# A change to a kernel

A Trainium2 kernel in raw Bass. Each change is traced through the code before it is run; then its result is given, and at the end why.

## The inputs

From the reference program:

~~~python
D_MODEL = 1024
BATCH = 1
SEQ = 1024
DEPTH = 1
CHUNK = 64
PLE_DIM = 256
HEAD_DIM = 64
SWA_HEADS = 8
SWA_KV_HEADS = 2
SWA_GROUP = SWA_HEADS // SWA_KV_HEADS
WINDOW = 128
SWA_BLOCK = WINDOW
FOX_HEADS = 8
FOX_BLOCK = 128
D_FF = 4 * D_MODEL
N_BRANCH = 2
RMS_EPS = 1e-6
SWA_Q = SWA_HEADS * HEAD_DIM
SWA_KV = SWA_KV_HEADS * HEAD_DIM
FOX_W = FOX_HEADS * HEAD_DIM
GATE_W = N_BRANCH * D_MODEL
SPLIT_POINTS = tuple(np.cumsum([SWA_Q, SWA_KV, SWA_KV, FOX_W, FOX_W, FOX_W, FOX_HEADS]).tolist())
D_IN = SPLIT_POINTS[-1] + GATE_W
N_MIXERS = 2
N_POOL_LAYERS = (DEPTH + N_MIXERS - 1) // N_MIXERS
N_GLA_LAYERS = DEPTH // N_MIXERS
POOL_WIDTH = D_MODEL
POOL_WINDOWS = (2, 4, 8, 16)
POOL_GROUPS = len(POOL_WINDOWS)
POOL_GROUP_DIM = POOL_WIDTH // POOL_GROUPS
GLA_HEADS = 4
GLA_KEY_WIDTH = D_MODEL // 2
GLA_VALUE_WIDTH = D_MODEL
GLA_HEAD_K = GLA_KEY_WIDTH // GLA_HEADS
GLA_HEAD_V = GLA_VALUE_WIDTH // GLA_HEADS
GLA_GATE_RANK = 16
GLA_GATE_NORMALIZER = 16.0
def setup_inputs(seed=0):
    out = dict(first_inputs(seed))
    for name, value in second_inputs(seed + 1).items():
        if name != "x":
            out[name + "_2"] = value
    return out
def setup_inputs(seed=0):
    import zlib
    import numpy as np
    out = dict(_drawn_inputs(seed))
    spreads = {}
    factors = {'g_mix': 7.282,
     'swa_sinks': 8.0,
     'g_mlp': 3.03,
     'g_ple': 8.0,
     'norm_w_2': 4.33,
     'pool_group_b_2': 5.348,
     'final_norm_w_2': 2.831}
    for name, (base, spread) in spreads.items():
        noise = np.random.default_rng([zlib.crc32(name.encode()), seed]).standard_normal(out[name].shape)
        drawn = base * np.exp(spread * noise) if base else spread * noise
        out[name] = __import__('jax').numpy.asarray(drawn.astype(out[name].dtype))
    for name, factor in factors.items():
        out[name] = (out[name] * factor).astype(out[name].dtype)
    return out
~~~

## The kernel

This version passes the check below. Parts that the changes do not touch are left out, as marked.

~~~python
from contextlib import ExitStack
import numpy as np
import concourse.bass as bass
from concourse import mybir
F32 = mybir.dt.float32
F32R = mybir.dt.float32r
ALU = mybir.AluOpType
ACT = mybir.ActivationFunctionType
AX_X = mybir.AxisListType.X
P = 128
D = 1024
NT = 8
EPS = 1e-6
FAR = 3e38
class Queue:
    def __init__(self, sem):
        self.sem, self.count, self.ops, self.met = sem, 0, [], {}
    def wait(self, *marks):
        for m in marks:
            if m is None:
                continue
            if isinstance(m, list):
                self.wait(*m)
            elif self.met.get(id(m[0]), 0) < m[1]:
                self.met[id(m[0])] = m[1]
                self.ops.append((None, m[0], m[1]))
    def do(self, fn, *marks, signal=True):
        self.wait(*marks)
        if not signal:
            self.ops.append((fn, None, 0))
            return None
        self.count += 1
        self.ops.append((fn, self.sem, 1))
        return (self.sem, self.count)
    def run(self, eng):
        for fn, sem, n in self.ops:
            if fn is None:
                eng.wait_ge(sem, n)
            elif sem is None:
                fn(eng)
            else:
                fn(eng).then_inc(sem, n)
class DmaSem:
    def __init__(self, sem):
        self.sem, self.count = sem, 0
def build(nc, A, out):
    ctx = ExitStack()
    with ctx:
        def new_sem(name):
            return ctx.enter_context(nc.semaphore(name))
# ... lines 51 to 53 left out
        def at(name, off, shape, dt=F32):
            n = int(np.prod(shape[1:])) * 4
# ... lines 56 to 64 stand in the diff
        INV = at("INV", o, [P, 4, 16])
        o += 256
# ... lines 67 to 70 left out
        OH = o
        H = at("H", OH, [P, NT, D])
        OU = OH + 32 * K
        UH = at("UH", OU, [P, NT, D], F32R)
        UL = at("UL", OU + 32 * K, [P, NT, D], F32R)
        OX = OU + 64 * K
        ident, causal, tri, ones = (CST[:, i, :] for i in range(4))
        PS = ctx.enter_context(nc.psum_tensor("PS", [P, 8, 512], F32))
        pe, act, dve, pool, sp = (Queue(new_sem(f"done_{n}")) for n in ("pe", "act", "dve", "pool", "sp"))
        def dma(dst, src, ds, *marks):
            sp.wait(*marks)
            ds.count += 16
            sp.ops.append((lambda e: e.dma_start(dst, src), ds.sem, 16))
            return (ds.sem, ds.count)
        def dsem(name):
            return DmaSem(new_sem(name))
        small_at = [0]
        def small(n):
            a = small_at[0]
            small_at[0] += n
            assert small_at[0] <= 256
            return SM[:, a:a + n]
        x_v = A["x"].rearrange("b (t p) d -> p (b t) d", p=P)
# ... lines 94 to 110 left out
        loads = []
# ... lines 112 to 117 left out
        def load_k4(w, r0, nk, c0):
            src = w[r0:r0 + nk * P, c0:c0 + 256].rearrange("(k p) c -> p k c", p=P)
            return load([(lambda s: s[:, 0:nk * 256].rearrange("p (k c) -> p k c", k=nk), src)], nk * 256)
        class Slab:
            def __init__(self, idx, per, width):
                self.idx, self.per, self.width = idx, per, width
# ... lines 124 to 130 stand in the diff
            return Slab([load_k2(w, r0 + 256 * j, c0) for j in range(nk // 2)], 2, 512)
        def slab256(w, r0, c0, nk=8):
# ... lines 133 to 145 left out
        S_qa = slab512(w_in, 0, 0)
# ... lines 147 to 157 left out
        S_pg = [slab512(w_pg, 0, 512 * j) for j in range(2)]
        S_pi = []
# ... lines 160 to 187 stand in the diff
            for n, (k, g) in enumerate(steps):
                last_use[k] = n
            ends = [None] * len(groups)
            of_load = {}
            for slab in release:
                for k in ks:
                    ld = slab.load_of(k)
                    of_load[ld] = max(of_load.get(ld, 0), last_use[k])
            for n, (k, g) in enumerate(steps):
                o_ap, b, operands = groups[g]
                (sh, sl), (mh, ml), marks = operands(k)
                first, last = k == ks[0], k == ks[-1]
                if first:
                    pe.wait(freed[b])
                pe.wait(marks)
                pe.do(lambda e, o_ap=o_ap, sh=sh, mh=mh, first=first: e.matmul(o_ap, sh, mh, start=first, stop=False),
                      signal=False)
                pe.do(lambda e, o_ap=o_ap, sh=sh, ml=ml: e.matmul(o_ap, sh, ml, start=False, stop=False), signal=False)
                out_of = [ld for ld, m in of_load.items() if m == n]
                mark = pe.do(lambda e, o_ap=o_ap, sl=sl, mh=mh, last=last:
                             e.matmul(o_ap, sl, mh, start=False, stop=last), signal=last or bool(out_of))
# ... lines 209 to 215 stand in the diff
        u_ready = [None] * NT
        def by_columns(slab, j, half, b, hi=None, lo=None, ready=None, kin=None):
            hi, lo, ready = hi or UH, lo or UL, ready or u_ready
            t0, t1 = 512 * half, 512 * half + 512
            def operands(k):
                r = ready(k, half) if callable(ready) else ready[4 * half:4 * half + 4]
                return slab.at(k, 128 * j, 128 * j + 128), (hi[:, k, t0:t1], lo[:, k, t0:t1]), \
                    [split_done[slab.load_of(k)], r]
            return (bank(b), b, operands)
        def by_tokens(slab, t, b, c0=0, c1=512, hi=None, lo=None, ready=None, o_ap=None):
            hi, lo = hi or UH, lo or UL
            def operands(k):
                r = ready(k, t) if callable(ready) else (ready or u_ready)[t]
# ... lines 229 to 242 stand in the diff
            return dve.do(lambda e: e.scalar_tensor_tensor(out=XS[i][:, :], in0=src, scalar=rst[:, t:t + 1], in1=gain,
                                                           op0=ALU.mult, op1=ALU.mult), r, a, gain_ready)
        def to_u(t, xs_mark, *marks):
            i = t % 2
            for q in range(2):
                b, = banks(1)
                pe.wait(freed[b], xs_mark, c_ready)
                for k in range(4):
                    m = pe.do(lambda e, k=k, q=q, b=b: e.transpose(
                        PS[:, b, P * k:P * k + P], XS[i][:, P * (4 * q + k):P * (4 * q + k) + P], ident),
                              signal=(k == 3))
                xs_read[i] = m
                src = PS[:, b, :].rearrange("p (k c) -> p k c", k=4)
                hi, lo = (v[:, 4 * q:4 * q + 4, P * t:P * t + P] for v in (UH, UL))
                a = act.do(lambda e, src=src, hi=hi: e.activation(hi, src, ACT.Copy), m, *marks)
                freed[b] = u_ready[t] = dve.do(lambda e, src=src, hi=hi, lo=lo: e.tensor_tensor(
                    lo, src, hi.bitcast(F32), ALU.subtract), a, *marks)
        x_ds = [dsem(f"x{t}") for t in range(NT)]
        c_ds = dsem("consts")
# ... lines 262 to 272 stand in the diff
        dma(bf, row("b_forget"), sc_ds)
        dma(snk, row("swa_sinks"), sc_ds)
# ... lines 275 to 286 stand in the diff
        KD = at("KD", OX + 16 * K, [P, 2, D])
# ... lines 288 to 293 stand in the diff
                bs = banks(4)
                gr = [(j, h) for h in range(2) for j in (j0, j0 + 1)]
                ends = products([by_columns(slab, j, h, bs[n]) for n, (j, h) in enumerate(gr)], range(8), "seq",
                                release=[slab] if j0 else ())
                for n, (j, h) in enumerate(gr):
                    freed[bs[n]] = done[j, h] = act.do(
# ... lines 300 to 306 stand in the diff
        ends = products([by_columns(S_ms, 0, h, bs[h]) for h in range(2)], range(8))
        kd_done = []
# ... lines 309 to 317 left out
        bs = banks(4)
        va_done, f_done = {}, {}
# ... lines 320 to 341 left out
        gst_ds = [dsem("gst0"), dsem("gst1")]
        gate_stored = {}
        stored = [None, None]
        n_st = 0
        last_gate = None
        for s in range(4):
            for j0 in (0, 2):
                bs = banks(4)
                gr = [(j, h) for j in (j0, j0 + 1) for h in range(2)]
                ends = products([by_columns(S_gt[s], j, h, bs[n]) for n, (j, h) in enumerate(gr)], range(8), "kout",
                                release=[S_gt[s]] if j0 else ())
                last_gate = ends[-1]
                for n, (j, h) in enumerate(gr):
# ... lines 355 to 372 stand in the diff
        free_u = last_gate
        bias_ready = dma(BIAS[:, :, :], A["c_bias"], dsem("bias"), free_u)
        def turn_probs(src_blocks, src_mark, b_of):
            got = []
            for q0 in range(0, len(src_blocks), 4):
                blk = src_blocks[q0:q0 + 4]
                b = b_of(q0 // 4)
                pe.wait(freed[b], src_mark)
# ... lines 381 to 388 left out
                if q is act:
                    freed[b] = q.do(lambda e, dst=dst, b=b, w=w: e.activation(dst, PS[:, b, 0:w], ACT.Copy), m, pt_read[i], xs_read)
                else:
# ... lines 392 to 426 stand in the diff
            s0 = P * (n - 1) if n else 0
            sb = 2 * (i % 2)
            pe.wait(freed[sb], freed[sb + 1], kd_done, [qa_done[j, n // 4] for j in range(4)])
            for a in range(4):
                h = 4 * g + a
                r = slice(64 * (h % 2), 64 * (h % 2) + 64)
# ... lines 433 to 468 stand in the diff
            nk = 2 if n else 1
            _, rden, got = stage[i]
            b = 6 + i % 2
            pe.wait(freed[b], [m for _, m in got], [va_done[t] for t in range(max(n - 1, 0), n + 1)])
            for a in range(4):
                for k in range(nk):
# ... lines 475 to 477 left out
                    m = pe.do(lambda e, a=a, k=k, pi=pi, blk=blk, tile=tile: e.matmul(
                        PS[:, b, 64 * a:64 * a + 64], PT[pi][:, blk % 4, :], VA[:, tile, 64 * g:64 * g + 64],
# ... lines 480 to 494 stand in the diff
            if LAGT <= i < len(units) + LAGT:
# ... lines 496 to 503 stand in the diff
            for q in range(2):
                b = bb[q]
                pe.wait(freed[b], c_done, c_ready)
                for k in range(4):
                    col = C3[:, 4 * q + k, h:h + 1]
# ... lines 509 to 523 stand in the diff
            n = P * (t + 1)
            r = slice(64 * (h % 2), 64 * (h % 2) + 64)
            sb = 2 * (i % 2)
            pe.wait(freed[sb], freed[sb + 1], [qb_done[h // 2, x] for x in range(2)], [kb_done[h // 2, x] for x in range(2)])
            for c0 in range(0, n, 512):
                c1 = min(n, c0 + 512)
                m = pe.do(lambda e, c0=c0, c1=c1: e.matmul(PS[:, sb + c0 // 512, 0:c1 - c0], QB[r, h // 2, P * t:P * t + P],
# ... lines 531 to 561 stand in the diff
            got, rden = fst[i]
            b = 6 + i % 2
            pe.wait(freed[b], [m for _, m in got], [vb_done[k] for k in range(t + 1)])
            for k in range(t + 1):
                pi = got[k // 4][0]
                m = pe.do(lambda e, k=k, pi=pi: e.matmul(PS[:, b, 0:64], PT[pi][:, k % 4, :], VB[:, k, 64 * h:64 * h + 64],
# ... lines 568 to 585 stand in the diff
        turn[0] = 0
        pe_mark = (pe.sem, pe.count)
        ot_ready = {}
        ot_end = None
        for src, hi, lo, done, br in ((OA, OAH, OAL, [oa_done[14], oa_done[15]], 0), (OB, OBH, OBL, [attn_end], 1)):
            for j in range(4):
                for hf in range(2):
                    b, = banks(1)
                    pe.wait(freed[b], done)
# ... lines 595 to 602 left out
        Y = [at(f"Y{i}", OX + 40 * K + 4096 * i, [P, 2, 512]) for i in range(2)]
        g_in_ds = [dsem("g_in0"), dsem("g_in1")]
# ... lines 605 to 642 left out
        h_done = {}
# ... lines 644 to 667 left out
        xs_m, u_free = {}, {}
        def norm_mlp(t, end):
            u_free[t] = end
            if t >= 2:
# ... lines 672 to 687 stand in the diff
        r_read, n_r = [y_end, y_end], [0]
        hid_ready, hid_free = {}, [y_end]
        PST = at("PST", OX + 40 * K, [P, NT, 256])
        p_in = dma(PST[:, :, :], p_v, dsem("p_in"), mix_ready[7, 0], mix_ready[7, 1])
        def squared_relu(j, hf, b, end):
            i = n_r[0] % 2
            n_r[0] += 1
            d = slice(512 * hf, 512 * hf + 512)
            freed[b] = m = dve.do(lambda e: e.tensor_scalar(R[i][:, :], bank(b), 0.0, None, ALU.max), end, r_read[i],
                                  g_read, y_read)
            a = act.do(lambda e: e.activation(HH[:, j, d], R[i][:, :], ACT.Square), m, hid_free)
            s = pool.do(lambda e: e.tensor_tensor(R2[i][:, :], R[i][:, :], R[i][:, :], ALU.mult), m, r_read[i])
            hid_ready[j, hf] = r_read[i] = dve.do(lambda e: e.tensor_tensor(
                HL[:, j, d], R2[i][:, :], HH[:, j, d].bitcast(F32), ALU.subtract), a, s, hid_free)
        last_f1 = None
        gbp_ready = None
        ff2_end = {}
        def norm_ple(t, end):
            u_free[t] = last_f1
# ... lines 707 to 723 stand in the diff
                for t0 in (0, 4):
                    bs = banks(4)
                    op = lambda t, b: by_tokens(s2, t, b, hi=HH, lo=HL, ready=lambda k, t: hid_ready[k, t // 4])
                    rel = [s2] if t0 else ()
# ... lines 728 to 739 left out
                    end = (pe.sem, pe.count)
            hid_free[0] = end
        ff_end = (pe.sem, pe.count)
# ... lines 743 to 745 left out
        for j in range(2):
            for hf in range(2):
                b, = banks(1)
                pe.wait(freed[b], p_in)
# ... lines 750 to 769 left out
        proj_end = (pe.sem, pe.count)
# ... lines 771 to 773 left out
        gb2_ready = dma(GB2[:, :], row("norm_w_2"), dsem("gain2"), proj_end)
        sg_read, n_sg = [proj_end] * 4, [0]
        h2_ds = [dsem(f"h2_{t}") for t in range(NT)]
        h2_stored, h_read = {}, {}
        def ple(t, c, b, end):
# ... lines 779 to 789 stand in the diff
            m = dve.do(lambda e: e.scalar_tensor_tensor(out=H[:, t, :], in0=H[:, t, :], scalar=rst[:, t:t + 1],
                                                        in1=GB[:, :], op0=ALU.mult, op1=ALU.mult), r, a, gbf_ready)
# ... lines 792 to 794 left out
        for c in range(2):
            for t0 in (0, 4):
                bs = banks(4)
                for n in range(4):
                    t = t0 + n
                    end, = products([by_tokens(S_pg[c], t, bs[n])], range(8), "seq",
                                    release=[S_pg[c]] if t == NT - 1 else ())
                    u_free[t] = end
                    ple(t, c, bs[n], end)
                    if c:
# ... lines 805 to 811 stand in the diff
        PLH, PLL = (at(f"PL{n}", OX + 32 * K + 8 * K * i, [P, 2, D], F32R) for i, n in enumerate("HL"))
        W0, W1 = (at(f"WN{i}", OX + 48 * K + 4160 * i, [P, 1040]) for i in range(2))
        h_free = [h2_stored[t] for t in range(NT)] + [h_read[7]]
# ... lines 815 to 820 left out
        def pooled(g, j, bs, ends):
# ... lines 822 to 841 left out
            pl_ready[j] = w_free[0] = dve.do(lambda e: e.tensor_tensor(PLL[:, j, :], dst[:, 16:1040],
                                                                       PLH[:, j, :].bitcast(F32), ALU.subtract), a, pl_free)
# ... lines 844 to 852 stand in the diff
            tile = 2 * g + j
# ... lines 854 to 856 left out
            freed[b] = m = dve.do(lambda e: e.scalar_tensor_tensor(out=y, in0=bank(b), scalar=pgb[:, tile:tile + 1], in1=y,
# ... lines 858 to 887 stand in the diff
            bs = banks(4)
# ... lines 889 to 898 left out
        out_ds = [dsem(f"out{i}") for i in range(4)]
# ... lines 900 to 931 left out
        sp.wait(*out_done)
# ... lines 933 to 985 left out
~~~

## The check

Each version is built for the chip and then run in the instruction-level simulator with its race detector on. The run must end, and the outputs must be finite and agree with the reference within bounds. A version can fail by a data race, a semaphore race, a deadlock, NaN or inf, wrong values, a read of memory that it has not written, or a refusal by the build. The simulator fills memory that was never written with NaN and refuses most reads of bytes that still belong to an earlier tile.

## Change 1, to the kernel above

~~~diff
--- before.py
+++ after.py
@@ -56,9 +56,10 @@
             assert off + n <= SIZE, (name, off, n)
             return nc.alloc_sbuf_tensor_at(name, list(shape), dt, offset=ARENA0 + off)
         K = 1024
-        RAW = at("RAW", 0, [P, 4, 1024])
-        RH = at("RH", 16 * K, [P, 4, 1024], F32R)
-        RL = at("RL", 32 * K, [P, 4, 1024], F32R)
+        NRAW, NRING = 2, 5
+        RAW = at("RAW", 0, [P, NRAW, 1024])
+        RH = at("RH", 8 * K, [P, NRING, 1024], F32R)
+        RL = at("RL", 28 * K, [P, NRING, 1024], F32R)
         o = 48 * K
         CST = at("CST", o, [P, 4, 128])
         o += 2048
@@ -124,7 +125,7 @@
             def load_of(self, k):
                 return self.idx[k // self.per]
             def at(self, k, c0, c1):
-                s = self.load_of(k) % 4
+                s = self.load_of(k) % NRING
                 a = (k % self.per) * self.width
                 return RH[:, s, a + c0:a + c1], RL[:, s, a + c0:a + c1]
         def slab512(w, r0, c0, nk=8):
@@ -160,28 +161,37 @@
         for g in range(4):
             S_pi.append((slab256(w_pi, 0, 256 * g), slab256(w_pi, 0, D + 256 * g), slab256(w_gr, 256 * g, 0, 2)))
         S_po = [slab512(w_po, 0, 512 * j) for j in range(2)]
-        raw_ds = [dsem(f"raw{i}") for i in range(4)]
+        raw_ds = [dsem(f"raw{i}") for i in range(NRAW)]
         landed, split_done = {}, {}
         def fetch(i):
             if i >= len(loads):
                 return
             for view, src in loads[i][0]:
-                landed[i] = dma(view(RAW[:, i % 4, :]), src, raw_ds[i % 4], split_done.get(i - 4))
+                landed[i] = dma(view(RAW[:, i % NRAW, :]), src, raw_ds[i % NRAW], split_done.get(i - NRAW))
         def split(i, released=None):
             if i >= len(loads):
                 return
-            n, s = loads[i][1], i % 4
-            m = act.do(lambda e: e.activation(RH[:, s, 0:n], RAW[:, s, 0:n], ACT.Copy), landed[i], released)
-            split_done[i] = dve.do(lambda e: e.tensor_tensor(RL[:, s, 0:n], RAW[:, s, 0:n], RH[:, s, 0:n].bitcast(F32),
+            n, s, r = loads[i][1], i % NRING, i % NRAW
+            m = act.do(lambda e: e.activation(RH[:, s, 0:n], RAW[:, r, 0:n], ACT.Copy), landed[i], released)
+            split_done[i] = dve.do(lambda e: e.tensor_tensor(RL[:, s, 0:n], RAW[:, r, 0:n], RH[:, s, 0:n].bitcast(F32),
                                                              ALU.subtract), m, released)
-            fetch(i + 4)
+            fetch(i + NRAW)
+        late_splits = []
+        def flush_splits():
+            for i, mark in late_splits:
+                split(i, mark)
+            late_splits.clear()
         freed = [None] * 8
-        turn = [0]
+        turn, held = [0], []
         def banks(n):
-            got = [(turn[0] + j) % 8 for j in range(n)]
-            turn[0] = (turn[0] + n) % 8
+            got = []
+            while len(got) < n:
+                if turn[0] not in held:
+                    got.append(turn[0])
+                turn[0] = (turn[0] + 1) % 8
             return got
-        def products(groups, ks, order="kout", release=()):
+        def products(groups, ks, order="kout", release=(), between=None):
+            flush_splits()
             last_use = {}
             steps = [(k, g) for k in ks for g in range(len(groups))] if order == "kout" else \
                 [(k, g) for g in range(len(groups)) for k in ks]
@@ -209,7 +219,12 @@
                 if last:
                     ends[g] = mark
                 for ld in sorted(out_of):
-                    split(ld + 4, mark)
+                    if n == len(steps) - 1:
+                        late_splits.append((ld + NRING, mark))
+                    else:
+                        split(ld + NRING, mark)
+                if between and k in between and g == len(groups) - 1:
+                    between[k]()
             return ends
         def bank(b, n=512):
             return PS[:, b, 0:n]
@@ -229,14 +244,14 @@
                 return (hi[:, k, P * t:P * t + P], lo[:, k, P * t:P * t + P]), slab.at(k, c0, c1), \
                     [split_done[slab.load_of(k)], r]
             return (bank(b, c1 - c0) if o_ap is None else o_ap, b, operands)
-        ssq, rms, rst = small(NT), small(NT), small(NT)
+        ssq, rms, rst, mhalf = small(NT), small(NT), small(NT), small(1)
+        mhalf_done = pool.do(lambda e: e.memset(mhalf, -0.5))
         XS = [at(f"XS{i}", OX + 48 * K + 4096 * i, [P, D]) for i in range(2)]
         xs_read = [None, None]
         def rstd(t, src, scratch, *marks):
             a = act.do(lambda e: e.activation(scratch, src, ACT.Square, accum_out=ssq[:, t:t + 1]), *marks)
-            b = dve.do(lambda e: e.tensor_scalar(rms[:, t:t + 1], ssq[:, t:t + 1], 1.0 / D, EPS, ALU.mult, ALU.add), a)
-            c = act.do(lambda e: e.activation(rms[:, t:t + 1], rms[:, t:t + 1], ACT.Sqrt), b)
-            return a, dve.do(lambda e: e.reciprocal(rst[:, t:t + 1], rms[:, t:t + 1]), c)
+            b = pool.do(lambda e: e.tensor_scalar(rms[:, t:t + 1], ssq[:, t:t + 1], 1.0 / D, EPS, ALU.mult, ALU.add), a)
+            return a, pool.do(lambda e: e.tensor_tensor(rst[:, t:t + 1], rms[:, t:t + 1], mhalf, ALU.pow), b, mhalf_done)
         def norm(t, src, gain, gain_ready, *marks):
             i = t % 2
             a, r = rstd(t, src, XS[i][:, :], xs_read[i], *marks)
@@ -262,11 +277,14 @@
         g_ds, sc_ds = dsem("gain"), dsem("small_consts")
         x_in = [dma(H[:, 0, :], x_v[:, 0, :], x_ds[0])]
         gb_ready = dma(GB[:, :], row("g_mix"), g_ds)
+        x_in.append(dma(H[:, 1, :], x_v[:, 1, :], x_ds[1]))
         c_ready = dma(CST[:, :, :], A["c_mats"].rearrange("i p c -> p i c"), c_ds)
-        for t in range(1, NT):
+        for t in (2, 3):
             x_in.append(dma(H[:, t, :], x_v[:, t, :], x_ds[t]))
-            if t % 2:
-                fetch(t // 2)
+        fetch(0)
+        fetch(1)
+        for t in range(4, NT):
+            x_in.append(dma(H[:, t, :], x_v[:, t, :], x_ds[t]))
         bf, snk = small(8), small(8)
         pgb, psc = small(8), small(8)
         dma(INV[:, :, :], A["c_inv"], sc_ds)
@@ -275,12 +293,13 @@
         dma(pgb, A["pool_group_b_2"], sc_ds)
         sc_ready = dma(psc, A["pool_scale_2"], sc_ds)
         xs_m = {}
-        for t in range(NT):
+        def first_norm(t):
             xs_m[t] = norm(t, H[:, t, :], GB[:, :], gb_ready, x_in[t])
             to_u(t, xs_m[t])
-            if t % 2:
-                split(t // 2)
-        x_read = xs_m[NT - 1]
+        for t in range(4):
+            first_norm(t)
+            if t:
+                split(t - 1)
         QB = at("QB", OH, [P, 4, D])
         KB = at("KB", OH + 16 * K, [P, 4, D])
         QA = at("QA", OX, [P, 4, D])
@@ -288,6 +307,17 @@
         VB = at("VB", OX + 24 * K, [P, NT, 512])
         VA = at("VA", OX + 40 * K, [P, NT, P])
         GST = [at(f"GST{i}", OX + 44 * K + 2048 * i, [P, 512]) for i in range(2)]
+        def first_half_first(slab, between, evac):
+            for hf in range(2):
+                bs = banks(4)
+                held[:] = bs
+                ends = products([by_columns(slab, j, hf, bs[j]) for j in range(4)], range(8), "kout",
+                                release=[slab] if hf else (), between=None if hf else between)
+                held.clear()
+                for j in range(4):
+                    evac(j, hf, bs[j], ends[j])
+                if not hf:
+                    turn[0] = (bs[0] + 4) % 8
         def heads(slab, dst, scale, *marks):
             done = {}
             for j0 in (0, 2):
@@ -300,7 +330,17 @@
                         lambda e, b=bs[n], j=j, h=h: e.activation(dst[:, j, 512 * h:512 * h + 512], bank(b), ACT.Copy,
                                                                   scale=scale), ends[n], *marks)
             return done
-        qa_done = heads(S_qa, QA, 0.125)
+        qa_done = {}
+        def qa_evac(j, h, b, end):
+            freed[b] = qa_done[j, h] = act.do(lambda e: e.activation(QA[:, j, 512 * h:512 * h + 512], bank(b), ACT.Copy,
+                                                                     scale=0.125), end)
+        def late_first(t):
+            def f():
+                first_norm(t)
+                split(t - 1)
+            return f
+        first_half_first(S_qa, {2 * t - 8: late_first(t) for t in range(4, NT)}, qa_evac)
+        x_read = xs_m[NT - 1]
         F = small(64)
         F3 = F.rearrange("p (t h) -> p t h", t=NT)
         bs = banks(2)
@@ -355,18 +395,16 @@
                     i = n_st % 2
                     n_st += 1
                     g = GST[i][:, :]
-                    freed[bs[n]] = m = act.do(lambda e, g=g, b=bs[n]: e.activation(g, bank(b), ACT.Exp, scale=-1.0),
+                    freed[bs[n]] = m = act.do(lambda e, g=g, b=bs[n]: e.activation(g, bank(b), ACT.Sigmoid),
                                               ends[n], stored[i])
-                    m = dve.do(lambda e, g=g: e.tensor_scalar(g, g, 1.0, None, ALU.add), m)
-                    m = dve.do(lambda e, g=g: e.reciprocal(g, g), m)
                     gate_stored[4 * s + j, h] = stored[i] = dma(gates_d[4 * s + j, :, 512 * h:512 * h + 512], g,
                                                                 gst_ds[i], m)
         OA = at("OA", OU, [P, NT, 512])
         OB = at("OB", OU + 16 * K, [P, NT, 512])
         T = [at(f"T{i}", OU + 32 * K + 4096 * i, [P, D]) for i in range(2)]
-        E = [at(f"E{i}", OU + 40 * K + 4096 * i, [P, D]) for i in range(2)]
-        BIAS = at("BIAS", OU + 48 * K, [P, 8, 256])
-        NC = [at(f"NC{i}", OU + 48 * K + 8192 * i, [P, 2, D]) for i in range(2)]
+        E = [at(f"E{i}", OU + 40 * K + 4096 * i, [P, D]) for i in range(4)]
+        BIAS = at("BIAS", OU + 56 * K, [P, 8, 256])
+        NC = [at(f"NC{i}", OU + 56 * K + 4096 * i, [P, D]) for i in range(2)]
         PT = [at(f"PT{i}", OX + 48 * K + 2048 * i, [P, 4, P]) for i in range(4)]
         pt_read = [None] * 4
         n_pt = [0]
@@ -392,35 +430,38 @@
                     freed[b] = q.do(lambda e, dst=dst, b=b, w=w: e.tensor_copy(dst, PS[:, b, 0:w]), m, pt_read[i], xs_read)
                 got.append((i, freed[b]))
             return got
-        FT = at("FT", OU + 56 * K, [P, 6, 64])
-        fa, fe, fw, fl, fm, LF = (FT[:, i, :] for i in range(6))
         C = small(64)
-        fd = [f_done[t] for t in range(NT)]
-        m1 = dve.do(lambda e: e.tensor_scalar(fm, F, 0.0, None, ALU.min), fd, free_u)
-        m2 = dve.do(lambda e: e.tensor_scalar(fa, F, -1.0, None, ALU.mult), fd)
-        m2 = dve.do(lambda e: e.tensor_tensor(fa, F, fa, ALU.min), m2)
-        m3 = act.do(lambda e: e.activation(fe, fa, ACT.Exp), m2)
-        m4 = dve.do(lambda e: e.tensor_scalar(fw, fe, 1.0, None, ALU.add), m3)
-        m5 = act.do(lambda e: e.activation(fl, fw, ACT.Ln), m4)
-        m6 = dve.do(lambda e: e.tensor_scalar(fa, fw, -1.0, None, ALU.add), m4, m3)
-        m6 = dve.do(lambda e: e.tensor_tensor(fa, fe, fa, ALU.subtract), m6)
-        m7 = dve.do(lambda e: e.reciprocal(fw, fw), m5, m6)
-        m7 = dve.do(lambda e: e.tensor_tensor(fa, fa, fw, ALU.mult), m7)
-        m7 = dve.do(lambda e: e.tensor_tensor(fl, fl, fa, ALU.add), m7)
-        lf_done = dve.do(lambda e: e.tensor_tensor(LF, fm, fl, ALU.subtract), m7, m1)
-        LF3 = LF.rearrange("p (t h) -> p t h", t=NT)
-        b, = banks(1)
-        pe.wait(freed[b], lf_done, c_ready)
-        for t in range(NT):
-            for j in range(t + 1):
-                m = pe.do(lambda e, t=t, j=j, b=b: e.matmul(PS[:, b, 8 * t:8 * t + 8], tri if j == t else ones,
-                                                            LF3[:, j, :], start=(j == 0), stop=(j == t)),
-                          signal=(t == NT - 1 and j == t))
-        freed[b] = c_done = dve.do(lambda e, b=b: e.tensor_copy(C, PS[:, b, 0:64]), m)
-        mx, nm, es, den, rd = (small(8) for _ in range(5))
+        C3 = C.rearrange("p (t h) -> p t h", t=NT)
+        def forget_gates():
+            FT = at("FT", OX + 44 * K, [P, 6, 64])
+            fa, fe, fw, fl, fm, LF = (FT[:, i, :] for i in range(6))
+            fd = [f_done[t] for t in range(NT)]
+            m1 = dve.do(lambda e: e.tensor_scalar(fm, F, 0.0, None, ALU.min), fd, stored)
+            m2 = dve.do(lambda e: e.tensor_scalar(fa, F, -1.0, None, ALU.mult), fd)
+            m2 = dve.do(lambda e: e.tensor_tensor(fa, F, fa, ALU.min), m2)
+            m3 = act.do(lambda e: e.activation(fe, fa, ACT.Exp), m2)
+            m4 = dve.do(lambda e: e.tensor_scalar(fw, fe, 1.0, None, ALU.add), m3)
+            m5 = act.do(lambda e: e.activation(fl, fw, ACT.Ln), m4)
+            m6 = dve.do(lambda e: e.tensor_scalar(fa, fw, -1.0, None, ALU.add), m4, m3)
+            m6 = dve.do(lambda e: e.tensor_tensor(fa, fe, fa, ALU.subtract), m6)
+            m7 = dve.do(lambda e: e.reciprocal(fw, fw), m5, m6)
+            m7 = dve.do(lambda e: e.tensor_tensor(fa, fa, fw, ALU.mult), m7)
+            m7 = dve.do(lambda e: e.tensor_tensor(fl, fl, fa, ALU.add), m7)
+            lf_done = dve.do(lambda e: e.tensor_tensor(LF, fm, fl, ALU.subtract), m7, m1)
+            LF3 = LF.rearrange("p (t h) -> p t h", t=NT)
+            b = 6
+            pe.wait(freed[b], lf_done, c_ready)
+            for t in range(NT):
+                for j in range(t + 1):
+                    m = pe.do(lambda e, t=t, j=j, b=b: e.matmul(PS[:, b, 8 * t:8 * t + 8], tri if j == t else ones,
+                                                                LF3[:, j, :], start=(j == 0), stop=(j == t)),
+                              signal=(t == NT - 1 and j == t))
+            freed[b] = dve.do(lambda e, b=b: e.tensor_copy(C, PS[:, b, 0:64]), m)
+            return freed[b]
+        mx, nm, es, den, rd = small(8), small(8), small(8), small(8), small(16)
         units = [(g, n) for n in range(NT) for g in range(2)]
         stage = {}
-        t_read, e_read, rd_read, rs_read = [None] * 2, [None] * 2, [None] * 2, [None] * 2
+        t_read, e_read, rd_read, den_read = [None] * 2, [None] * 4, [None] * 4, [None] * 2
         def swa_scores(i):
             g, n = units[i]
             w = 256 if n else P
@@ -433,36 +474,36 @@
                 m = pe.do(lambda e, a=a, h=h, r=r: e.matmul(PS[:, sb + a % 2, 256 * (a // 2):256 * (a // 2) + w],
                                                             QA[r, h // 2, P * n:P * n + P], KD[r, g, s0:s0 + w],
                                                             start=True, stop=True), signal=(a == 3))
-            s = PS[:, sb:sb + 2, :].rearrange("p b (a c) -> p a b c", a=2)[:, :, :, 0:w]
             tv = T[i % 2][:, :].rearrange("p (a c) -> p a c", a=4)[:, :, 0:w]
-            tv4 = T[i % 2][:, :].rearrange("p (a b c) -> p a b c", a=2, b=2)[:, :, :, 0:w]
-            bv = BIAS[:, 4 * g:4 * g + 4, 256 - w:256].rearrange("p (a b) c -> p a b c", a=2)
-            t1 = dve.do(lambda e: e.tensor_tensor(tv4, s, bv, ALU.add), m, bias_ready, t_read[i % 2], free_u)
+            q = slice(4 * (i % 2), 4 * (i % 2) + 4)
+            for a in range(4):
+                c = 4 * (i % 2) + a
+                t1 = dve.do(lambda e, a=a, c=c: e.tensor_tensor_reduce(
+                    tv[:, a, :], PS[:, sb + a % 2, 256 * (a // 2):256 * (a // 2) + w], BIAS[:, 4 * g + a, 256 - w:256],
+                    1.0, -FAR, ALU.add, ALU.max, mx[:, c:c + 1]), m, bias_ready, t_read[i % 2], free_u)
             freed[sb] = freed[sb + 1] = t1
-            q = slice(4 * (i % 2), 4 * (i % 2) + 4)
-            t2 = dve.do(lambda e: e.tensor_reduce(mx[:, q], tv, AX_X, ALU.max), t1)
-            t2 = dve.do(lambda e: e.tensor_tensor(mx[:, q], mx[:, q], snk[:, 4 * g:4 * g + 4], ALU.max), t2, sc_ready)
-            t3 = dve.do(lambda e: e.tensor_scalar(nm[:, q], mx[:, q], -1.0, None, ALU.mult), t2, rs_read[i % 2])
-            ev = E[i % 2][:, :].rearrange("p (a c) -> p a c", a=4)[:, :, 0:w]
+            t2 = dve.do(lambda e: e.tensor_tensor(mx[:, q], mx[:, q], snk[:, 4 * g:4 * g + 4], ALU.max), t1, sc_ready)
+            t3 = dve.do(lambda e: e.tensor_scalar(nm[:, q], mx[:, q], -1.0, None, ALU.mult), t2, t_read[i % 2])
+            ev = E[i % 4][:, :].rearrange("p (a c) -> p a c", a=4)[:, :, 0:w]
             ms = []
             for a in range(4):
                 c = 4 * (i % 2) + a
                 ms.append(act.do(lambda e, a=a, c=c: e.activation(ev[:, a, :], tv[:, a, :], ACT.Exp, bias=nm[:, c:c + 1],
-                                                                  accum_out=den[:, c:c + 1]), t3, e_read[i % 2], rd_read[i % 2]))
+                                                                  accum_out=den[:, c:c + 1]), t3, e_read[i % 4], den_read[i % 2]))
             t_read[i % 2] = ms[-1]
-            t4 = dve.do(lambda e: e.tensor_tensor(es[:, q], snk[:, 4 * g:4 * g + 4], mx[:, q], ALU.subtract), t2, rd_read[i % 2])
+            t4 = dve.do(lambda e: e.tensor_tensor(es[:, q], snk[:, 4 * g:4 * g + 4], mx[:, q], ALU.subtract), t2)
             t5 = act.do(lambda e: e.activation(es[:, q], es[:, q], ACT.Exp), t4)
             t6 = dve.do(lambda e: e.tensor_tensor(den[:, q], den[:, q], es[:, q], ALU.add), t5, ms[-1])
-            t7 = dve.do(lambda e: e.reciprocal(rd[:, q], den[:, q]), t6)
-            rs_read[i % 2] = t5
+            t7 = dve.do(lambda e: e.reciprocal(rd[:, 4 * (i % 4):4 * (i % 4) + 4], den[:, q]), t6, rd_read[i % 4])
+            den_read[i % 2] = t7
             stage[i] = (ms[-1], t7)
         def swa_turn(i):
             g, n = units[i]
             nk = 2 if n else 1
-            ev = E[i % 2][:, :].rearrange("p (a k c) -> p a k c", a=4, k=2)
+            ev = E[i % 4][:, :].rearrange("p (a k c) -> p a k c", a=4, k=2)
             blocks = [ev[:, a, k, :] for a in range(4) for k in range(nk)]
             got = turn_probs(blocks, stage[i][0], lambda q: 4 + q)
-            e_read[i % 2] = (pe.sem, pe.count)
+            e_read[i % 4] = (pe.sem, pe.count)
             stage[i] += (got,)
         def swa_values(i):
             g, n = units[i]
@@ -480,15 +521,15 @@
                         start=(k == 0), stop=(k == nk - 1)), signal=(k == nk - 1))
             for pi, _ in got:
                 pt_read[pi] = m
-            q = slice(4 * (i % 2), 4 * (i % 2) + 4)
+            q = slice(4 * (i % 4), 4 * (i % 4) + 4)
             freed[b] = dve.do(lambda e: e.tensor_tensor(
                 OA[:, n, 256 * g:256 * g + 256].rearrange("p (a c) -> p a c", a=4),
                 PS[:, b, 0:256].rearrange("p (a c) -> p a c", a=4),
                 rd[:, q].unsqueeze(2).to_broadcast([P, 4, 64]), ALU.mult), m, rden, free_u)
-            rd_read[i % 2] = freed[b]
+            rd_read[i % 4] = freed[b]
             oa_done[i] = freed[b]
         oa_done = {}
-        LAGT, LAGV = 1, 2
+        LAGT, LAGV = 2, 3
         for i in range(len(units) + LAGV):
             if i >= LAGV:
                 swa_values(i - LAGV)
@@ -496,8 +537,9 @@
                 swa_turn(i - LAGT)
             if i < len(units):
                 swa_scores(i)
+            if i == 6:
+                c_done = forget_gates()
         nc_done, nc_read = {}, [None, None]
-        C3 = C.rearrange("p (t h) -> p t h", t=NT)
         def fox_keys(h):
             i = h % 2
             bb = (6, 7)
@@ -509,15 +551,13 @@
                     m = pe.do(lambda e, k=k, b=b, col=col: e.matmul(PS[:, b, P * k:P * k + P],
                                                                     col.to_broadcast([P, P]), ident, start=True,
                                                                     stop=True), signal=(k == 3))
-                freed[b] = a = act.do(lambda e, q=q, b=b: e.activation(NC[i][:, 0, 512 * q:512 * q + 512], bank(b), ACT.Copy,
+                freed[b] = a = act.do(lambda e, q=q, b=b: e.activation(NC[i][:, 512 * q:512 * q + 512], bank(b), ACT.Copy,
                                                                        scale=-1.0), m, nc_read[i], oa_done[15], free_u)
-            nc_done[h] = [a, pool.do(lambda e: e.tensor_tensor(
-                NC[i][:, 1, :].rearrange("p (k c) -> p k c", k=NT), NC[i][:, 0, :].rearrange("p (k c) -> p k c", k=NT),
-                causal.unsqueeze(1).to_broadcast([P, NT, P]), ALU.add), a, nc_read[i], c_ready)]
-        fmx, fnm, fden, frd = (small(2) for _ in range(4))
-        funits = [(h, t) for h in range(8) for t in range(NT)]
+            nc_done[h] = a
+        fmx, fnm, fden, frd = small(2), small(2), small(4), small(4)
+        funits = [(h, t) for h in range(8) for t in reversed(range(NT))]
         fst = {}
-        fnm_read, frd_read = [None] * 2, [None] * 2
+        fnm_read, frd_read, fden_read = [None] * 2, [None] * 4, [None] * 4
         ob_done = {}
         def fox_scores(i):
             h, t = funits[i]
@@ -531,31 +571,28 @@
                                                            KB[r, h // 2, c0:c1], start=True, stop=True),
                           signal=(c1 == n))
             s = PS[:, sb:sb + 2, :].rearrange("p b c -> p (b c)")
-            tv, ev = T[i % 2], E[i % 2]
+            tv, ev, ncv = T[i % 2], E[i % 4], NC[h % 2]
             cq = C3[:, t, h:h + 1]
-            j = i % 2
-            if t:
-                m = dve.do(lambda e: e.scalar_tensor_tensor(out=tv[:, 0:n - P], in0=s[:, 0:n - P], scalar=cq,
-                                                            in1=NC[h % 2][:, 0, 0:n - P], op0=ALU.add, op1=ALU.add),
-                           m, nc_done[h], c_done, t_read[j])
-            t1 = dve.do(lambda e: e.scalar_tensor_tensor(out=tv[:, n - P:n], in0=s[:, n - P:n], scalar=cq,
-                                                         in1=NC[h % 2][:, 1, n - P:n], op0=ALU.add, op1=ALU.add),
-                        m, nc_done[h], c_done, t_read[j])
+            j, j4 = i % 2, i % 4
+            km = pool.do(lambda e: e.tensor_tensor(ncv[:, n - P:n], ncv[:, n - P:n], causal, ALU.add), nc_done[h],
+                         nc_read[h % 2] if t < NT - 1 else None, c_ready)
+            t1 = dve.do(lambda e: e.tensor_tensor_reduce(tv[:, 0:n], s[:, 0:n], ncv[:, 0:n], 1.0, -FAR, ALU.add, ALU.max,
+                                                         fmx[:, j:j + 1]), m, km, nc_done[h], t_read[j])
             freed[sb] = freed[sb + 1] = t1
             nc_read[h % 2] = t1
-            t2 = dve.do(lambda e: e.tensor_reduce(fmx[:, j:j + 1], tv[:, 0:n], AX_X, ALU.max), t1, m)
-            t3 = dve.do(lambda e: e.tensor_scalar(fnm[:, j:j + 1], fmx[:, j:j + 1], -1.0, None, ALU.mult), t2, fnm_read[j])
+            t2 = dve.do(lambda e: e.tensor_tensor(fmx[:, j:j + 1], fmx[:, j:j + 1], cq, ALU.add), t1, c_done)
+            t3 = dve.do(lambda e: e.tensor_tensor(fnm[:, j:j + 1], cq, fmx[:, j:j + 1], ALU.subtract), t2, fnm_read[j])
             t4 = act.do(lambda e: e.activation(ev[:, 0:n], tv[:, 0:n], ACT.Exp, bias=fnm[:, j:j + 1],
-                                               accum_out=fden[:, j:j + 1]), t3, e_read[j], frd_read[j])
+                                               accum_out=fden[:, j4:j4 + 1]), t3, e_read[j4], fden_read[j4])
             t_read[j] = fnm_read[j] = t4
             fst[i] = (t4,)
         def fox_turn(i):
             h, t = funits[i]
-            blocks = [E[i % 2][:, P * k:P * k + P] for k in range(t + 1)]
+            blocks = [E[i % 4][:, P * k:P * k + P] for k in range(t + 1)]
             got = turn_probs(blocks, fst[i][0], lambda q: 4 + q)
-            e_read[i % 2] = (pe.sem, pe.count)
-            j = i % 2
-            rden = dve.do(lambda e: e.reciprocal(frd[:, j:j + 1], fden[:, j:j + 1]), fst[i][0], frd_read[j])
+            e_read[i % 4] = (pe.sem, pe.count)
+            j = i % 4
+            rden = fden_read[j] = dve.do(lambda e: e.reciprocal(frd[:, j:j + 1], fden[:, j:j + 1]), fst[i][0], frd_read[j])
             fst[i] = (got, rden)
         def fox_values(i):
             h, t = funits[i]
@@ -568,18 +605,20 @@
                                                          start=(k == 0), stop=(k == t)), signal=(k == t))
             for pi, _ in got:
                 pt_read[pi] = m
-            j = i % 2
+            j = i % 4
             freed[b] = frd_read[j] = ob_done[i] = act.do(lambda e: e.activation(
                 OB[:, t, 64 * h:64 * h + 64], PS[:, b, 0:64], ACT.Copy, scale=frd[:, j:j + 1]), m, rden, free_u)
+        LAGT, LAGV = 3, 4
+        fox_keys(0)
         for i in range(len(funits) + LAGV):
             if i >= LAGV:
                 fox_values(i - LAGV)
             if LAGT <= i < len(funits) + LAGT:
                 fox_turn(i - LAGT)
             if i < len(funits):
-                if funits[i][1] == 0:
-                    fox_keys(funits[i][0])
                 fox_scores(i)
+                if i % 8 == 4 and i < 56:
+                    fox_keys(i // 8 + 1)
         attn_end = ob_done[63]
         OAH, OAL = (at(f"OA{n}", OH + 16 * K * i, [P, 4, D], F32R) for i, n in enumerate("HL"))
         OBH, OBL = (at(f"OB{n}", OX + 16 * K * i, [P, 4, D], F32R) for i, n in enumerate("HL"))
@@ -672,16 +711,6 @@
                 to_u(t - 2, xs_m[t - 2], u_free[t - 2])
             xs_m[t] = norm(t, H[:, t, :], GB[:, :], gb_ready, h_done[t])
         into_h(S_mx, lambda s, t, b: by_tokens(s, t, b, ready=lambda k, t: mix_ready[k, t // 4]), "kout", norm_mlp)
-        def start_columns(slab, j0, late, release, evac):
-            bs = banks(2)
-            for n in range(2):
-                e0, = products([by_columns(slab, j0 + n, 0, bs[n])], range(8), "seq")
-                evac(j0 + n, 0, bs[n], e0)
-                late(n)
-            bs = banks(2)
-            ends = products([by_columns(slab, j0 + n, 1, bs[n]) for n in range(2)], range(8), "kout", release=release)
-            for n in range(2):
-                evac(j0 + n, 1, bs[n], ends[n])
         HH, HL = (at(f"HID{n}", OX + 16 * K * i, [P, 4, D], F32R) for i, n in enumerate("HL"))
         R = [at(f"R{i}", OX + 32 * K + 2048 * i, [P, 512]) for i in range(2)]
         R2 = [at(f"RR{i}", OX + 36 * K + 2048 * i, [P, 512]) for i in range(2)]
@@ -707,17 +736,18 @@
             xs_m[t] = norm(t, H[:, t, :], GB[:, :], gbp_ready, h_done[t])
         for c in range(8):
             s1, s2a, s2b = S_ff[c]
-            for j0 in (0, 2):
-                rel = [s1] if j0 else ()
-                if c == 0 and j0 == 0:
-                    start_columns(s1, 0, lambda n: to_u(6 + n, xs_m[6 + n], u_free[6 + n]), rel, squared_relu)
-                    continue
-                bs = banks(4)
-                gr = [(j, hf) for j in (j0, j0 + 1) for hf in range(2)]
-                ends = products([by_columns(s1, j, hf, bs[n]) for n, (j, hf) in enumerate(gr)], range(8), "kout", release=rel)
-                last_f1 = ends[-1]
-                for n, (j, hf) in enumerate(gr):
-                    squared_relu(j, hf, bs[n], ends[n])
+            if c == 0:
+                first_half_first(s1, {2: lambda: to_u(6, xs_m[6], u_free[6]), 5: lambda: to_u(7, xs_m[7], u_free[7])},
+                                 squared_relu)
+            else:
+                for j0 in (0, 2):
+                    bs = banks(4)
+                    gr = [(j, hf) for j in (j0, j0 + 1) for hf in range(2)]
+                    ends = products([by_columns(s1, j, hf, bs[n]) for n, (j, hf) in enumerate(gr)], range(8), "kout",
+                                    release=[s1] if j0 else ())
+                    last_f1 = ends[-1]
+                    for n, (j, hf) in enumerate(gr):
+                        squared_relu(j, hf, bs[n], ends[n])
             if c == 0:
                 gbp_ready = dma(GB[:, :], row("g_ple"), g_ds, xs_m[7])
             for cc, s2 in ((0, s2a), (1, s2b)):
@@ -779,11 +809,9 @@
             i = n_sg[0] % 4
             n_sg[0] += 1
             s, d = SG[i][:, :], slice(512 * c, 512 * c + 512)
-            freed[b] = m = act.do(lambda e: e.activation(s, bank(b), ACT.Exp, scale=-1.0), end, sg_read[i])
-            m = dve.do(lambda e: e.tensor_scalar(s, s, 1.0, None, ALU.add), m)
-            m = dve.do(lambda e: e.reciprocal(s, s), m)
+            freed[b] = m = act.do(lambda e: e.activation(s, bank(b), ACT.Sigmoid), end, sg_read[i])
             m = pool.do(lambda e: e.tensor_tensor(s, s, PP[:, t, d], ALU.mult), m, pp_done[t, c])
-            h_done[t] = sg_read[i] = pool.do(lambda e: e.tensor_tensor(H[:, t, d], H[:, t, d], s, ALU.add), m, h_done[t])
+            h_done[t] = sg_read[i] = dve.do(lambda e: e.tensor_tensor(H[:, t, d], H[:, t, d], s, ALU.add), m, h_done[t])
         def finish_first(t):
             i = t % 2
             a, r = rstd(t, H[:, t, :], XS[i][:, :], xs_read[i], h_done[t])
@@ -805,7 +833,7 @@
                         if t >= 2:
                             to_u(t - 2, xs_m[t - 2], u_free[t - 2])
                         finish_first(t)
-        ple_end = (pool.sem, pool.count)
+        ple_end = [(pool.sem, pool.count), h_done[NT - 1]]
         YH = [at(f"YH{i}", (OH, OX)[i], [P, 4, D], F32R) for i in range(2)]
         YL = [at(f"YL{i}", (OH, OX)[i] + 16 * K, [P, 4, D], F32R) for i in range(2)]
         YF = [at(f"YF{i}", (OH, OX)[i] + 16 * K, [P, 4, D]) for i in range(2)]
@@ -844,9 +872,7 @@
         def silu(g, j, hf, b, end):
             tile = 2 * g + j
             z = YF[tile // 4][:, tile % 4, 512 * hf:512 * hf + 512]
-            m = act.do(lambda e: e.activation(z, bank(b), ACT.Exp, scale=-1.0), end, h_free, ple_end, proj_end)
-            m = dve.do(lambda e: e.tensor_scalar(z, z, 1.0, None, ALU.add), m)
-            m = dve.do(lambda e: e.reciprocal(z, z), m)
+            m = act.do(lambda e: e.activation(z, bank(b), ACT.Sigmoid), end, h_free, ple_end, proj_end)
             freed[b] = silu_done[tile, hf] = dve.do(lambda e: e.scalar_tensor_tensor(
                 out=z, in0=bank(b), scalar=psc[:, tile:tile + 1], in1=z, op0=ALU.mult, op1=ALU.mult), m, sc_ready)
         def mixed(g, j, hf, b, end):
@@ -858,30 +884,32 @@
                                                                    op0=ALU.add, op1=ALU.mult), end, silu_done[tile, hf])
             a = act.do(lambda e: e.activation(yh, y, ACT.Copy), m, h_free, ple_end)
             y_done[tile, hf] = dve.do(lambda e: e.tensor_tensor(yl, y, yh.bitcast(F32), ALU.subtract), a)
-        def pair():
-            turn[0] += turn[0] % 2
-            turn[0] %= 8
-            return banks(2)
         for g in range(4):
             su, sg, sw = S_pi[g]
+            gr = [(j, hf) for j in range(2) for hf in range(2)]
             if g == 0:
-                ba, bb = pair(), pair()
-                e00, = products([by_columns(su, 0, 0, ba[0])], range(8), "seq")
-                to_u(6, xs_m[6], u_free[6])
-                e10, = products([by_columns(su, 1, 0, bb[0])], range(8), "seq")
-                to_u(7, xs_m[7], u_free[7])
-                e01, e11 = products([by_columns(su, 0, 1, ba[1]), by_columns(su, 1, 1, bb[1])], range(8), "kout", release=[su])
-                pooled(g, 0, ba, [e00, e01])
-                pooled(g, 1, bb, [e10, e11])
+                bu, bs = (0, 1, 2, 3), (4, 5, 6, 7)
+                turn[0] = 4
+                eu, eg = {}, {}
+                for hf in range(2):
+                    between = None if hf else {3: lambda: to_u(6, xs_m[6], u_free[6]), 6: lambda: to_u(7, xs_m[7], u_free[7])}
+                    held[:] = bu
+                    eu[0, hf], eu[1, hf] = products([by_columns(su, j, hf, bu[2 * j + hf]) for j in range(2)], range(8),
+                                                    "kout", release=[su] if hf else (), between=between)
+                    held.clear()
+                    eg[0, hf], eg[1, hf] = products([by_columns(sg, j, hf, bs[2 * j + hf]) for j in range(2)], range(8),
+                                                    "kout", release=[sg] if hf else ())
+                turn[0] = 0
+                for j in range(2):
+                    pooled(g, j, bu[2 * j:2 * j + 2], [eu[j, 0], eu[j, 1]])
+                ends = [eg[x] for x in gr]
             else:
-                ba, bb = pair(), pair()
-                ends = products([by_columns(su, j, hf, (ba, bb)[j][hf]) for j in range(2) for hf in range(2)], range(8),
-                                "kout", release=[su])
-                pooled(g, 0, ba, ends[0:2])
-                pooled(g, 1, bb, ends[2:4])
-            bs = banks(4)
-            gr = [(j, hf) for j in range(2) for hf in range(2)]
-            ends = products([by_columns(sg, j, hf, bs[n]) for n, (j, hf) in enumerate(gr)], range(8), "kout", release=[sg])
+                bu = banks(4)
+                ends = products([by_columns(su, j, hf, bu[2 * j + hf]) for j, hf in gr], range(8), "kout", release=[su])
+                for j in range(2):
+                    pooled(g, j, bu[2 * j:2 * j + 2], ends[2 * j:2 * j + 2])
+                bs = banks(4)
+                ends = products([by_columns(sg, j, hf, bs[n]) for n, (j, hf) in enumerate(gr)], range(8), "kout", release=[sg])
             u_end = ends[-1]
             for n, (j, hf) in enumerate(gr):
                 silu(g, j, hf, bs[n], ends[n])
~~~

### Trace

1. Hunks in order.
- Ring: RAW gets 2 slots at 0, RH 5 at 8K, RL 5 at 28K; `Slab.at`, `raw_ds`, `fetch`, `split` are re-indexed.
- `late_splits`, `held`, `between` added; a last-step release is deferred to the next `products`.
- `rstd` moves to pool with `ALU.pow` and `mhalf`.
- Start-up DMAs reordered; norms 4..7 move into `first_half_first(S_qa, ...)`.
- Three Exp/add/reciprocal chains become `ACT.Sigmoid`.
- E gets 4 buffers; BIAS, NC move to OU+56K; FT moves to OX+44K; `forget_gates` runs at SWA trip 6 on bank 6.
- SWA: `tensor_tensor_reduce` into `mx`; `rd` 16 wide; lags 2, 3.
- FOX: t reversed, in-place causal add on NC, lags 3, 4, `fox_keys` earlier.
- `start_columns` removed; the H add in `ple` moves to dve; pool layer g == 0 uses fixed banks.

2. Space. RAW 0..8K, RH 8..28K, RL 28..48K, CST at 48K. E: OU+40K..56K. BIAS is 8·256·4 = 8K and the two NC are 4K each: both end at OU+64K = OX. `small`: 25 + 32 + 64 + 64 + 48 + 12 = 245 ≤ 256 on printed calls; any others are left out.

3. Ring. `raw_ds[r]`: `fetch(i)` waits `split_done[i-2]`, which follows the full `landed[i-2]`, so one load per semaphore is in flight. Splits 0..2 come with t = 1..3, splits 3..6 from `late_first(4..7)`. Prefilled splits are 0..6, seven loads, for a ring of 5 slots. The passing code prefilled 4 loads for 4 slots.

4. Following that count. `late_first(t)` calls `split(t - 1)` for t = 4..7 at k = 0, 2, 4, 6 of half 0. So `split(5)` runs at k = 4 (t = 6) and `split(6)` at k = 6 (t = 7), both with `released=None`. Slot 5 % 5 = 0 and 6 % 5 = 1. S_qa is `slab512(w_in, 0, 0)` with nk = 8: four loads, and it is the first slab printed after `loads = []`, so idx 0..3 in slots 0..3 (lines 133 to 145 are left out; the passing prefill `split(0..3)` agrees with it). Half 0 has `release=()`; half 1 reads k = 0..7 again, so loads 0 and 1 are still needed in slots 0 and 1.

5. Is the write of `split(5)` ordered? `act.do(activation(RH[:, 0, 0:n], RAW[:, 1, 0:n]), landed[5], None)`. PE's earlier readers of RH slot 0 are half-0 matmuls at k = 0, 1. On act, the write follows `to_u(6)`'s copies, which wait on PE transpose marks issued after the k = 4 matmuls; the Trainium skill, PSUM — Partial Sum Buffer, states that matmuls start and complete in program order. The dve write of RL waits that act mark. Write-after-read is closed. The first-time writes of slot 0 (`split(0)`) are behind `split_done[0]`, waited by PE at k = 0, so the chain covers them too. `split(6)` at k = 6 against the readers at k = 2, 3 closes the same way through `to_u(7)`.

6. The later reads. Half 1, k = 0: marks are `split_done[0]` (already met) and `u_ready[4:8]`. `u_ready[7]` is the dve subtract in `to_u(7)`. The dve count of `u_ready[7]` is above that of `split_done[5]`, issued earlier on dve and itself waiting for the act write. PE is therefore ordered after `split(5)` and reads load 5's weights as rows 0..255 of w_in for QA half 1: wrong data, ordered.

7. `split(6)` is issued after `first_norm(7)`, so its act write of RH slot 1 and dve write of RL slot 1 come after `u_ready[7]`. Half 1 at k = 2, 3 reads slot 1 with marks `split_done[1]` and `u_ready[4:8]`. What else does PE wait on between? `freed[b]` for the half-1 banks. Banks: `to_u(0..3)` take 0..7, turn = 0, half 0 has bs = 0..3 held, `to_u(4..7)` take 4,5; 6,7; 4,5; 6,7. `turn[0] = 4`, so half 1 uses 4..7, whose `freed` marks are dve subtracts of `to_u(6)` and `to_u(7)`, none later than `u_ready[7]`. The half-0 evacuations on act come after `split(6)`, but PE does not wait on them in half 1 (`freed[0..3]`). At k = 0, 1 the marks are `split_done[0]`; at k = 2, `split_done[1]`. No PE wait reaches the act or dve count of `split(6)`. `landed[6]` needs only `split_done[4]`, issued at k = 2 of half 0. So the act write of `RH[:, 1, :]` and the dve write of `RL[:, 1, :]` are unordered against the PE reads of slot 1 at half 1, k = 2, 3. That is a data race.

8. Further effect. Half 1 releases loads 0..3 with `split(ld + 5)`: `split(5)` and `split(6)` run a second time. The second `split(5)` reads RAW slot 1, which `fetch(7)` (issued by the first `split(5)`) has refilled with load 7; it waits only `landed[5]` and its PE mark, so it is unordered against that DMA as well. It then calls `fetch(7)` again. These come at k = 1 of half 1 (n = 7) and later, around the same place as step 7, and are also data races on RAW. Does the first `split(6)` have good source data? RAW slot 0, `fetch(6)` from `split(4)`: landed and waited.

9. Build-time lookups. At k = 4 of half 0, load 2 has `split_done[2]`; at k = 6, load 3 was split at k = 0. `landed[5]` comes from `split(3)`, `landed[6]` from `split(4)`. No missing key, and no wait on a later instruction, so no deadlock here.

10. Legality. `ALU.pow` on pool has SBUF operands only; whether pool accepts pow the Trainium skill does not say. `tensor_tensor_reduce` has one PSUM input and one SBUF input, and `s[:, 0:n]` spans two adjacent banks on one partition. No printed rule refuses these; a build refusal stays possible.

11. Remaining places, all later in the run. `forget_gates`: FT overlays GST, `m1` waits `stored`, later dve ops inherit the wait; bank 6 waits `freed[6]` from `swa_values(2)`. SWA `es` loses `rd_read`: t4 of unit i+2 follows a wait on t1, t2 of that unit, later dve counts than t6 of unit i. FOX: `km` on tile t waits `nc_read` from tile t+1, and tile t reads columns below 128(t+1), only its own block masked. `fox_keys(h+1)` waits `nc_read[(h+1)%2]`, the last t1 of head h−1, which waited its `km`. PT: FOX turn takes at most 2 buffers per unit and values lag by one, so 4 suffice with `pt_read`. `ple_end` now includes `h_done[7]`.

12. Weighing. The prefill of seven loads into five slots is certain on every schedule: slot 0 gives wrong QA weights, and slot 1 is written by `split(6)` with no order against half-1 matmuls, with RAW races beside it. Wrong values would show only at the end, while the race is met early in the first slab. An unknown refusal of pow or of the fused reduce would come earlier but no line shows it. The forecast is a data race on RH/RL slot 1 or RAW.

Verdict before the run: it fails with a data race (chance of passing: 3 in 100).

### Result

The version failed with a data race.

~~~text
RaceCondition: Single-core race (core 0)
READ(RH_50) without proper synchronization with prior op WRITE(RH_50) which is Activation instruction #31, but this READ is only synchronized with Activation instructions through #30.
Prior Instruction I-10181 : ACT Activation wait:S[raw0]>=96 out=[dt.float32r@RH_50_set+1024:[[5120, 128], [1, 528]]] in=[dt.float32@RAW_49_set:[[2048, 128], [1, 528]], 0, 1, 0] func=ActivationFunctionType.Copy  update:S[done_act]++1
Current Instruction I-841 :  PE Matmult out=[dt.float32@PS_set+2048:[[4096, 128], [1, 512]]] in=[dt.float32r@UH_57_set+2560:[[8192, 128], [1, 512]], dt.float32r@RH_50_set+1024:[[5120, 128], [1, 128]]] start_tensor_calc=False stop_tensor_calc=False tile_size=(128, 128) tile_position=(0, 0) 
~~~

## Trying a fix

Steps 4 and 7 found it: ACT #31 is `split(6)`, writing `RH` at +1024 (slot 1) at width 528, while PE reads that slot for k = 2 in half 1 (`UH` +2560, bank 4). The prefill must stop at `NRING` loads; later splits belong to `release`.

~~~diff
--- before.py
+++ after.py
@@ -338,5 +338,6 @@
             def f():
                 first_norm(t)
-                split(t - 1)
+                if t - 1 < NRING:
+                    split(t - 1)
             return f
         first_half_first(S_qa, {2 * t - 8: late_first(t) for t in range(4, NT)}, qa_evac)
~~~

Splits 0 to 4 now fill five distinct slots, and half 1 releases loads 0 to 3 into splits 5 to 8, each once and behind its PE mark. `fetch(5)` and `fetch(6)` still come from splits 3 and 4, so no key is missing and no space changes. The double refill of `RAW` goes as well. The remaining risk is a fault hidden further on, in the attention or pool hunks, whose printed marks look ordered. Chance of passing: 79 in 100.

The patched version passed the check.

The run confirms the prefill bound: nothing else that the check tests fails in the patched version, which was not run on a chip. This is a cure. It gives up the early splits of loads 5 and 6, which had no free slot, and keeps five slots and `late_first`. The run tested no later hunk alone. The printed code shows no other prefill that needs this guard.

## Why change 1 failed

The rule comes from the code: load i lives in slot `i % NRING`, so a split past the first `NRING` loads must be ordered after the last matmul on the load that it replaces. `products` does this by passing that matmul's mark to `split`. The kernel before the change kept this by prefilling four loads into four slots.

A chip would be harmed (not run): on every schedule half 1 reads load 5 in place of load 0 in the part of slot 0 that `split(5)` overwrites.

The trace in hindsight. Steps 4 and 7 decided the case and hold. Step 3 is false in one clause: "one load per semaphore is in flight". The repeated `split(5)` calls `fetch(7)` again without a wait for the first to land, so two can be in flight on `raw1`. Step 4 took idx 0..3 for `S_qa` partly from left-out lines; the reported read at k = 2 agrees. Step 6 speaks of all of rows 0..255, which rests on the width of load 5 in left-out lines; the message shows that load 6 writes only 528 of the slot's 1024 elements. The faults of steps 6 and 8 were not reported separately, and the patched version does not have them. The doubts of step 10 are settled for the build and the simulator, which accept pool `ALU.pow` and `tensor_tensor_reduce`.

To carry over. When a ring's depth or its prefill loop changes, count the fills issued without a release mark against the number of slots. For any fill beyond that number, check that it is ordered after every read of the load that it overwrites, those of a later pass included, and that no release issues the same fill again.
